# A change to a kernel

A Trainium2 kernel in raw Bass. Each change is traced through the code before it is run; then its result is given, and at the end why.

## The inputs

From the reference program:

~~~python
D_MODEL = 1024
BATCH = 1
SEQ = 1024
DEPTH = 2
DEC_BATCH = 1
DEC_SEQ = 64
PAST_LEN = 256
CHUNK = 64
MIX_W = D_MODEL
W_A = MIX_W // 2
W_B = MIX_W - W_A
HD_A = 64
N_HEADS_A = W_A // HD_A
N_KV_A = 2
N_IDX = 4
IDX_DIM = 64
MAX_TOPK = 256
HD_B = 128
N_HEADS_B = W_B // HD_B
Q_BLOCK = 128
ROPE_THETA = 10000.0
EPS = 1e-6
IDX_SCALE = (IDX_DIM ** -0.5) * (N_IDX ** -0.5)
IN_SIZES = (W_A, N_KV_A * HD_A, N_KV_A * HD_A, W_A,
            N_IDX * IDX_DIM, IDX_DIM, N_IDX,
            W_B, W_B, W_B, W_B)
IN_W = sum(IN_SIZES)
kernel_name = 'hymba_dsa_retention_stream_step'
_drawn_inputs = setup_inputs
def setup_inputs(seed: int = 0) -> dict:
    key = jax.random.key(seed)
    ks = jax.random.split(key, 16)
    f32 = jnp.float32
    D = D_MODEL
    return {
        'x_prompt': jax.random.normal(ks[0], (BATCH, SEQ, D), f32),
        'x_sample': jax.random.normal(ks[1], (DEC_BATCH, DEC_SEQ, D), f32),
        'cache_k_a': jax.random.normal(ks[2], (DEPTH, DEC_BATCH, PAST_LEN, N_KV_A, HD_A), f32),
        'cache_v_a': jax.random.normal(ks[3], (DEPTH, DEC_BATCH, PAST_LEN, N_KV_A, HD_A), f32),
        'cache_kidx_a': jax.random.normal(ks[4], (DEPTH, DEC_BATCH, PAST_LEN, IDX_DIM), f32),
        'state_s_b': 0.5 * jax.random.normal(ks[5], (DEPTH, DEC_BATCH, N_HEADS_B, HD_B, HD_B), f32),
        'c_prompt': jax.random.normal(ks[6], (BATCH, D), f32),
        'c_sample': jax.random.normal(ks[7], (DEC_BATCH, D), f32),
        'w_ada': 0.5 * (D ** -0.5) * jax.random.normal(ks[8], (DEPTH, D, 3 * D), f32),
        'b_ada': 0.02 * jax.random.normal(ks[9], (DEPTH, 3 * D), f32),
        'g_pre': 1.0 + 0.05 * jax.random.normal(ks[10], (DEPTH, D), f32),
        'w_in': (D ** -0.5) * jax.random.normal(ks[11], (DEPTH, D, IN_W), f32),
        'w_out': (MIX_W ** -0.5) * jax.random.normal(ks[12], (DEPTH, MIX_W, D), f32),
        'g_post': 1.0 + 0.05 * jax.random.normal(ks[13], (DEPTH, D), f32),
    }
def setup_inputs(seed=0):
    import zlib
    import numpy as np
    out = dict(_drawn_inputs(seed))
    spreads = {}
    factors = {}
    for name, (base, spread) in spreads.items():
        noise = np.random.default_rng([zlib.crc32(name.encode()), seed]).standard_normal(out[name].shape)
        drawn = base * np.exp(spread * noise) if base else spread * noise
        out[name] = __import__('jax').numpy.asarray(drawn.astype(out[name].dtype))
    for name, factor in factors.items():
        out[name] = (out[name] * factor).astype(out[name].dtype)
    return out
~~~

## The kernel

This version passes the check below. Parts that the changes do not touch are left out, as marked.

~~~python
from contextlib import ExitStack
import numpy as np
import concourse.bass as bass
from concourse import mybir
ALU = mybir.AluOpType
ACT = mybir.ActivationFunctionType
F32 = mybir.dt.float32
F32R = mybir.dt.float32r
BF16 = mybir.dt.bfloat16
I32 = mybir.dt.int32
P = 128
D = 1024
KT = D // P
DEPTH = 2
SEQ = 1024
DEC = 64
PAST = 256
PT_ = SEQ // P
NT = PT_ + 1
SAMPLE = PT_
CHUNK = 64
HD = 64
TURN_QUARTER = 2
QUARTERS = 4
NKV = 2
GROUP = 4
NHB = 4
TOPK = 256
TOPK_S = min(TOPK, (PAST + DEC) // 4)
EPS = 1e-6
ATT_SCALE = HD ** -0.5
# ... lines 32 to 41 left out
SAMPLE_KEYS = SEQ
KEY_BLOCKS = PT_ + PAST // P + 1
SAMPLE_BLOCK = KEY_BLOCKS - 1
NKEYS = KEY_BLOCKS * P
# ... lines 46 to 49 left out
COLUMN = {t: n for n, t in enumerate(ON_DVE + ON_ACT)}
# ... lines 51 to 55 left out
def lct(g):
    return g // (NCH * NT), g // NT % NCH, g % NT
def kind(g):
    return KIND[lct(g)[1]] if 0 <= g < STEPS else None
# ... lines 60 to 62 left out
        if kind(g) in kinds:
# ... lines 64 to 69 left out
GATES = ordinals(("gate",))
HILO = ordinals(("idx", "att"))
ROPE_STEPS = sorted(ROPE)
RET_STEPS = sorted(RET)
HILO_STEPS = sorted(HILO)
ATT_STEPS = sorted(ATT)
def blocks_of(t):
    return (0, t + 1) if t < SAMPLE else (PT_, KEY_BLOCKS - PT_)
def valid_keys(t):
    return (t + 1) * P if t < SAMPLE else PAST + DEC
def key_parts(n):
    return [(a, min(512, n - a)) for a in range(0, n, 512)]
# ... lines 82 to 132 left out
def has_cache_turn(i):
    return kind(i) in ("idx", "att") and lct(i)[2] == SAMPLE - 1
# ... lines 135 to 164 left out
ADA_QUOTA = {**{t: 4 for t in range(3, NT)},
             **{step_of(0, RET0, 1) + 2 * n: 4 for n in range(NHB * NT // 2 - 1)}}
def ada_slices(g):
    before = sum(n for k, n in ADA_QUOTA.items() if k < g)
# ... lines 169 to 193 left out
    turns, logits = ["vec"], []
# ... lines 195 to 229 left out
RAWS = 3
# ... lines 231 to 241 left out
    if kind(g) not in ("ret", "gate"):
# ... lines 243 to 261 left out
class Ring:
    def __init__(self, banks, at, full, taken):
        self.banks, self.at, self.full, self.taken = banks, at, full, taken
    def place(self, key):
        return self.at[key] % len(self.banks), self.at[key] // len(self.banks)
    def bank(self, key):
        return self.banks[self.place(key)[0]]
    def wait_free(self, eng, key):
        slot, turn = self.place(key)
        if turn:
            eng.wait_ge(self.taken[slot], turn)
    def wait_full(self, eng, key):
        slot, turn = self.place(key)
        eng.wait_ge(self.full[slot], turn + 1)
    def wait_taken(self, eng, key):
        slot, turn = self.place(key)
        eng.wait_ge(self.taken[slot], turn + 1)
    def filled(self, ins, key):
        ins.then_inc(self.full[self.place(key)[0]], 1)
    def take(self, ins, key):
        ins.then_inc(self.taken[self.place(key)[0]], 1)
class Stores:
    def __init__(self, sem):
        self.sem, self.issued = sem, 0
    def add(self, dma):
        dma.then_inc(self.sem, 16)
        self.issued += 16
    def wait(self, eng):
        if self.issued:
            eng.wait_ge(self.sem, self.issued)
def build(nc, x_prompt, x_sample, cache_k_a, cache_v_a, cache_kidx_a, state_s_b, c_prompt, c_sample,
# ... lines 293 to 296 left out
    with ExitStack() as ctx:
        def sb(name, shape, dt=F32):
            return ctx.enter_context(nc.sbuf_tensor(name, shape, dt))
        def sem(name):
            return ctx.enter_context(nc.semaphore(name))
        mixed_dram = nc.dram_tensor("mixed_dram", (NT, P, D), F32, kind="Internal").ap()
        gates_dram = nc.dram_tensor("gates_dram", (NT, P, 512), F32, kind="Internal").ap()
        x_dram = nc.dram_tensor("x_dram", (NT, P, D), F32, kind="Internal").ap()
# ... lines 305 to 309 left out
        keys_hi = sb("keys_hi", [P, NKEYS], F32R)
        keys_lo = sb("keys_lo", [P, NKEYS], F32R)
        queries = sb("queries", [P, 2, GROUP, P], F32R)
# ... lines 313 to 315 left out
        U = sb("U", [P, 6016])
        cos_b = sb("cos_b", [P, PT_, 64])
        sin_b = sb("sin_b", [P, PT_, 2, 64])
        ident = sb("ident", [P, P])
# ... lines 320 to 323 left out
        by_cos_sin = sb("by_cos_sin", [P, 640])
# ... lines 325 to 327 left out
        post_gate = sb("post_gate", [P, DEPTH, KT, 2])
# ... lines 329 to 338 left out
        minus_half = sb("minus_half", [P, 1])
        input_mean = sb("input_mean", [P, 2, 1])
# ... lines 341 to 346 stand in the diff
        qkT = U[:, 1920:2688].rearrange("p (s n) -> p s n", s=3)
        attm = U[:, 2688:2944].rearrange("p (s n) -> p s n", s=2)
        k_dec = U[:, 2944:3200].rearrange("p (s n) -> p s n", s=2)
        state = U[:, 3200:3584].rearrange("p (s n) -> p s n", s=3)
        state_in = U[:, 3584:3712]
        state_out = U[:, 3712:3968].rearrange("p (s n) -> p s n", s=2)
        found = U[:, 3968:4992].bitcast(BF16).rearrange("p (s n) -> p s n", s=2)
        above = U[:, 3968:4992]
        tested = [U[:, 5504:6016].bitcast(BF16), probsT_more[:, 0:512].bitcast(BF16)]
# ... lines 356 to 361 left out
        probs = [U[:, 0:1024], U[:, 1024:2048], U[:, 3456:4480], probs_last]
        values = U[:, 2048:2048 + 2 * KEY_BLOCKS * HD].rearrange("p (n b e) -> p n b e", n=2, e=HD)
        probsT = [part.rearrange("p (h n) -> p h n", h=2)
                  for part in (U[:, 4480:5504], *(probsT_more[:, a:a + 1024] for a in (0, 1024, 2048)))]
        out_T = U[:, 5504:5760]
        bn6 = probs_last[:, 512:548].rearrange("p (s n) -> p s n", n=6)
# ... lines 368 to 374 stand in the diff
        square_dump = rows[:, 0, :].bitcast(BF16)[:, 0:512]
        relu = [U[:, 4096:4608], U[:, 4608:5120], U[:, 5120:5632], probs_last[:, 0:512]]
        xt_slots = [U[:, 0:1024], U[:, 1024:2048], probsT_more[:, 2048:3072]]
# ... lines 378 to 380 left out
        xn_slots = [U[:, 2048:3072], U[:, 3072:4096], probsT_more[:, 0:1024]]
        mixed = [score[:, 3584:4096], score[:, 4096:4608]]
        gate_rows = [U[:, 4096:5120], probsT_more[:, 1024:2048]]
# ... lines 384 to 397 left out
        def bank(name):
            return ctx.enter_context(nc.psum_tensor(name, [P, 512], F32))
# ... lines 400 to 436 left out
        sample_summed = sem("sample_summed")
        rope_done = sem("rope_done")
# ... lines 439 to 446 stand in the diff
        logit_full = [sem(f"logit_full{n}") for n in range(RB)]
        logit_taken = [sem(f"logit_taken{n}") for n in range(RB)]
# ... lines 449 to 467 left out
        dve_done = sem("dve_done")
# ... lines 469 to 478 left out
        turns = Ring(turn_banks, TURN_AT, turn_full, turn_taken)
# ... lines 480 to 482 left out
        def turns_of(g):
            return idx_turns if kind(g) == "idx" else turns
        def ada_row(n):
# ... lines 486 to 491 stand in the diff
            return P if t < SAMPLE else DEC
        def x_slot(n):
# ... lines 494 to 504 left out
        def wait_x(eng, n):
            eng.wait_ge(x_landed[x_slot(n)], 16 * (len(x_before(n)) + 1))
# ... lines 507 to 525 left out
        def wait_keys_free(eng, g):
            n = HILO[g]
            last_use = n - n % NT - 2 if n % NT < SAMPLE else n - NT
            for m in {n - 2, last_use}:
                if m >= 0:
                    j = HILO_STEPS[m]
                    t = lct(j)[2]
# ... lines 533 to 538 stand in the diff
        block = ctx.enter_context(nc.Block())
        @block.sync
        def _(sp):
# ... lines 542 to 550 left out
            def load_raw(n):
# ... lines 552 to 554 left out
                dst = w_raw[:, n % RAWS, :]
# ... lines 556 to 564 left out
                elif KIND[c] == "att":
                    n_ = c - ATT0
                    sp.dma_start(dst[:, 0:256], src[:, 256 * n_:256 * (n_ + 1)]).then_inc(raw_landed[n % RAWS], 16)
# ... lines 568 to 595 left out
            for dst, src in ((cos_b, t_cos_b), (sin_b, t_sin_b), (causal, t_causal)):
                sp.dma_start(dst[:], src).then_inc(tables_landed, 16)
# ... lines 598 to 608 left out
            for i in range(-1, STEPS + 2):
# ... lines 610 to 619 left out
                if kind(i) in ("idx", "att"):
# ... lines 621 to 624 left out
                    if kind(i) == "idx":
                        dst = ki_prompt[l, 0, t * P:(t + 1) * P, :] if t < SAMPLE else ki_sample[l, 0]
                    else:
                        h = c - ATT0
                        dst = k_prompt[l, 0, t * P:(t + 1) * P, h, :] if t < SAMPLE else k_sample[l, 0, :, h, :]
                        blk = t if t < SAMPLE else SAMPLE_BLOCK
                        vdst = v_prompt[l, 0, t * P:(t + 1) * P, h, :] if t < SAMPLE else v_sample[l, 0, :, h, :]
                        value_stores.add(sp.dma_start(vdst, values[0:n, h, blk, :]))
# ... lines 633 to 641 stand in the diff
                          .then_inc(cache_landed, 16)
                    if kind(i + 1) == "att":
# ... lines 644 to 656 left out
                if kind(j) == "ret" and lct(j)[2] in (SAMPLE - 1, SAMPLE):
                    l, c, t = lct(j)
                    logits.wait_taken(sp, ("kv", j))
                    dst = s_prompt if t < SAMPLE else s_sample
# ... lines 661 to 700 left out
                if kind(i) == "out" and lct(i)[1] == OUT1:
# ... lines 702 to 704 left out
                    if l == DEPTH - 1:
                        dst = y_prompt[0, t * P:(t + 1) * P, :] if t < SAMPLE else y_sample[0]
                    else:
                        dst = x_dram[t] if t < SAMPLE else x_dram[t, 0:DEC, :]
# ... lines 709 to 729 left out
        def _(pe):
            def ada(bank_, grp, k, src):
                at = 32 * ((grp + k) % 4)
                nc.tensor.matmul(bank_[at:at + 32, :], silu_c[:, k, :], src, start=(k < 4), stop=(k >= 4),
                                 skip_group_check=True).then_inc(ada_used, 1)
            def ada_columns(out, row):
                for q in range(4):
                    ins = nc.tensor.matmul(out[:, 2 * q:2 * q + 2], row[:, q * P:(q + 1) * P], cols[:, 4, 0:2],
                                           start=True, stop=True, skip_group_check=True)
                return ins
            def turn(key, pieces, ring=turns):
                ring.wait_free(pe, key)
                for n, piece in enumerate(pieces):
                    ins = nc.tensor.transpose(ring.bank(key)[:, n * P:(n + 1) * P], piece, ident[:])
                ring.filled(ins, key)
# ... lines 745 to 770 left out
            def dot_keys(i, q):
# ... lines 772 to 775 left out
                ring = ring_of(g)
# ... lines 777 to 783 left out
                for h, p in heads:
                    ring.wait_free(pe, ("l", g, h, p))
# ... lines 786 to 817 left out
            def turn_back(g):
                pe.wait_ge(out_taken, out_ordinal(g) + 1)
                turn(("o", g), [out_T[:, b * P:(b + 1) * P] for b in (0, 1)])
# ... lines 821 to 829 stand in the diff
                if dots_at(g + 1, q):
                    dot_keys(g + 1, q)
                if kind(g) == "ret" and q == 1:
                    turns.wait_taken(pe, ("q", g))
                    qk = qkT[:, RET[g] % 3, :]
                    logits.wait_free(pe, ("att", g))
                    logits.filled(nc.tensor.matmul(logits.bank(("att", g))[:, 0:P], qk[:, P:2 * P], qk[:, 0:P],
                                                   start=True, stop=True), ("att", g))
# ... lines 838 to 849 left out
            def late(g):
# ... lines 851 to 855 left out
                logits.wait_taken(pe, ("att", g))
                ins = nc.tensor.matmul(out_bank[:, 0:P], attm[:, r % 2, :], rows[:, ROPE[g] % 4, 256:384],
                                       start=True, stop=(t == 0))
                if t:
                    if t == SAMPLE:
                        pe.wait_ge(state_landed, 16 * (r // NT + 1))
                        before = state_in
                    else:
                        logits.wait_taken(pe, ("kv", g - 1))
                        before = state[:, r % 3, :]
# ... lines 866 to 893 left out
            def turn_group(n):
                grp = FIRST_GROUPS[n]
                pe.wait_ge(ada_rows_ready, n + 1)
                ada_columns(out_bank[:, 8 * grp:8 * grp + 8], ada_rows[grp]).then_inc(ada_turned, 1)
# ... lines 898 to 906 left out
            for i in range(-1, STEPS + 2):
                for q in range(QUARTERS):
                    if i + 1 < STEPS:
                        project(i + 1, q)
                    if q == (2 if kind(i + 1) == "idx" else 1):
                        for a in ada_slices(i + 1):
                            pe.wait_ge(more_landed[a % ADA_SLOTS], 16 * (a // ADA_SLOTS + 1))
                        for a in ada_slices(i + 1):
                            l, grp, k = ADA_LATER[a]
                            if k == 0 and a:
                                pe.wait_ge(ada_copied, a // KT)
# ... lines 918 to 926 stand in the diff
                        late(i - 2)
                    if q == QUARTERS - 1 and mixed_turn(i):
                        l, t = mixed_turn(i)
                        for u in (0, 1):
                            pe.wait_ge(mixed_landed[u], 16 * (l * NT + t + 1))
                            turn(("mix", l, t, u), [mixed[u][:, b * P:(b + 1) * P] for b in range(4)])
                    middle(i - 1, q)
                    if q == TURN_QUARTER and kind(i) in ("idx", "ret", "att"):
                        pe.wait_ge(rope_done, ROPE[i] + 1)
                        src = turned[:, ROPE[i] % 2, :]
                        turn(("q", i), [src[:, 0:P], src[:, P:2 * P]] +
                             ([] if kind(i) == "ret" else
                              [src[:, 256:384]]), turns_of(i))
                    if q == TURN_QUARTER and has_cache_turn(i):
                        n = sum(1 for k in range(i + 1) if has_cache_turn(k))
                        pe.wait_ge(cache_landed, 32 * n)
                        turn(("cache", i), [cache_rows[:, b].rearrange("p s e -> p (s e)") for b in range(2)])
                for l, t in hidden_turns(i):
                    turn_hidden(l, t)
                if gate_spread(i):
                    l, s = gate_spread(i)
# ... lines 948 to 959 stand in the diff
                act.dma_start(dst[:], src).then_inc(rows_landed, 16)
            r = 0
# ... lines 962 to 977 left out
            def square(src, total, signal, value, dump):
                if squared:
                    act.wait_ge(*squared[-1])
                nc.scalar.activation(dump, src, ACT.Square, scale=D ** -0.5, accum_out=total).then_inc(signal, 1)
                squared.append((signal, value))
            def split_weights(s):
# ... lines 984 to 991 left out
                nc.scalar.activation(w_hi[:, s % WS, 0:w], w_raw[:, n % RAWS, 0:w], ACT.Copy).then_inc(w_hi_ready, 1)
            def split_hidden(l, t):
                if l:
                    act.wait_ge(proj_done, step_of(l - 1, OUT1, t) + 1)
                for u in (0, 1):
                    turns.wait_taken(act, ("h", l, t, u))
                    nc.scalar.activation(high_half(t, u), by_slice(xn(l, t)[:, u * 512:(u + 1) * 512], t),
                                         ACT.Copy).then_inc(h_hi_ready, 1)
            def take_projection(g):
# ... lines 1001 to 1003 left out
                if kind(g - 1) == "idx" and kind(g) == "ret":
                    act.wait_ge(proj_taken, g)
                if t == SAMPLE:
                    w = WIDTH[c]
# ... lines 1008 to 1013 stand in the diff
                    ro = ROPE[g]
                    if ro >= 4:
# ... lines 1016 to 1018 left out
                    dst = rows[:, ro % 4, :]
                if kind(g) == "idx":
# ... lines 1021 to 1026 left out
                elif kind(g) == "ret":
# ... lines 1028 to 1034 left out
                    nc.scalar.activation(dst[:, 0:384], src[:, 0:384], ACT.Copy).then_inc(proj_taken, 1)
                elif kind(g) == "gate":
                    n = GATES[g]
                    before = sum(1 for k in GATES if k < g and lct(k)[2] % 2 == t % 2)
                    if before:
                        act.wait_ge(gate_stored[t % 2], 16 * before)
                    nc.scalar.activation(gate_a[:, t % 2, :], src[:], ACT.Silu).then_inc(proj_taken, 1)
                elif kind(g) == "att":
                    blk = t if t < SAMPLE else SAMPLE_BLOCK
                    nc.scalar.activation(values[:, c - ATT0, blk, :], src[:, 320:384], ACT.Copy)
                    nc.scalar.activation(dst[:, 0:320], src[:, 0:320], ACT.Copy).then_inc(proj_taken, 1)
                else:
                    half = c - OUT0
                    if half == 0:
                        dst = y0[:, t, :]
                        if t == 0:
                            act.wait_ge(neg_ready, (ATT[g - 3] + 1) * GROUP)
                    else:
                        dst = y1[t % 2]
                        if t >= 2:
                            act.wait_ge(x_new, l * NT + t - 1)
                    if g == STEPS - 1:
                        square(src[:], squares[:, t, 0, half:half + 1], last_squared, 1, square_dump)
                        nc.scalar.activation(dst, src[:], ACT.Copy).then_inc(proj_taken, 1)
# ... lines 1059 to 1067 left out
            def take_turn(g):
                ring = turns_of(g)
                ring.wait_full(act, ("q", g))
                src = ring.bank(("q", g))
                if kind(g) == "ret":
# ... lines 1073 to 1075 left out
                    turns.take(nc.scalar.activation(qkT[:, r % 3, :], src[:, 0:256], ACT.Copy), ("q", g))
                    t = lct(g)[2]
                    which, h = 3 if t == SAMPLE else 2, lct(g)[1] - RET0
                    if r >= 2:
                        logits.wait_full(act, ("kv", RET_STEPS[r - 2]))
# ... lines 1081 to 1102 stand in the diff
                    key = ("p", g, h, p)
                    u = PART_AT[g, p]
# ... lines 1105 to 1107 left out
                    turns.take(nc.scalar.activation(probsT[2 * (u % 2) + h // 2][:, h % 2, 0:m], turns.bank(key)[:, 0:m],
                                                    ACT.Copy), key)
            def copy_out(g):
# ... lines 1111 to 1113 left out
                nc.scalar.activation(out_T[:], out_bank[:, 0:256], ACT.Copy).then_inc(out_taken, 1)
            def middle(g, q):
# ... lines 1116 to 1131 left out
                if n is not None:
# ... lines 1133 to 1137 left out
                    nc.scalar.activation(probs[n % 4][:, 0:w], probs[n % 4][:, 0:w], ACT.Exp,
                                         bias=neg_max[:, n % 4:n % 4 + 1], scale=ATT_SCALE,
                                         accum_out=row_sum[:, ATT[g] % 3, h:h + 1]).then_inc(probs_ready, 1)
            def test_bit(g):
                l, b = lct(g)[0], tested_bit(g)
                for t in ON_ACT:
# ... lines 1144 to 1151 left out
                    elif n == 1:
                        turns.wait_full(act, ("ada", EARLY_GROUPS[-1]))
                    col = COLUMN[t]
                    nc.scalar.activation(tested[n % 2][:, 0:valid_keys(t)], scores(t)[:, 0:valid_keys(t)], ACT.Sign,
                                         bias=cand[:, col:col + 1].bitcast(F32) if b else 0.0, scale=-1.0,
                                         accum_out=cnt[:, col:col + 1]).then_inc(tested_act, 1)
# ... lines 1158 to 1166 left out
            def copy_group(n):
                grp = FIRST_GROUPS[n]
                act.wait_ge(ada_used, KT * (n + 1))
                nc.scalar.activation(ada_rows[grp], ada_banks[grp][:], ACT.Copy).then_inc(ada_rows_ready, 1)
            def split_half(u):
                turns.wait_taken(act, ("h", 0, 0, u))
                nc.scalar.activation(high_half(0, u), by_slice(xn(0, 0)[:, u * 512:(u + 1) * 512], 0),
                                     ACT.Copy).then_inc(h_hi_ready, 1)
# ... lines 1175 to 1191 left out
            for i in range(-1, STEPS + 2):
                if i < 0:
                    split_hidden(0, 1)
# ... lines 1195 to 1201 stand in the diff
                        late(i - 2)
                        if 0 <= i < STEPS and tested_bit(i) is not None:
                            test_bit(i)
                    if q == QUARTERS - 1 and mixed_turn(i):
                        l, t = mixed_turn(i)
                        act.wait_ge(proj_done, step_of(l, OUT0 - 1, t) + 1)
                        for u in (0, 1):
                            key = ("mix", l, t, u)
                            turns.wait_full(act, key)
                            nc.scalar.activation(high_half(t, u), by_slice(turns.bank(key)[:], t),
                                                 ACT.Copy).then_inc(mix_hi_ready, 1)
# ... lines 1213 to 1224 left out
                if i + 1 < STEPS and ada_group(i + 1) is not None:
# ... lines 1226 to 1229 left out
                    if n:
                        turns.wait_full(act, ("ada", n - 1))
                    nc.scalar.activation(ada_row(n), spare[:], ACT.Copy).then_inc(ada_copied, 1)
# ... lines 1233 to 1260 left out
        def _(pool):
            def lower_weights(s):
# ... lines 1263 to 1266 left out
                nc.gpsimd.tensor_tensor(w_lo[:, s % WS, 0:w], w_raw[:, n % RAWS, 0:w],
                                        w_hi[:, s % WS, 0:w].bitcast(F32), ALU.subtract).then_inc(w_lo_ready, 1)
            def lower_hidden(l, t):
                for u in (0, 1):
# ... lines 1271 to 1276 stand in the diff
                n = roots[0]
                pool.wait_ge(means_ready, n + 1)
                nc.gpsimd.tensor_tensor(rstd[:, n % 2, lo:hi], means[:, n % 2, lo:hi],
                                        minus_half[:].to_broadcast([P, hi - lo]), ALU.pow).then_inc(rstd_ready, 1)
# ... lines 1281 to 1293 left out
            def input_diagonal(l, t):
# ... lines 1295 to 1297 left out
                nc.gpsimd.tensor_scalar(input_mean[:, s, :], q[:, 0:1], q[:, 1:2], EPS, ALU.add,
                                        ALU.add).then_inc(input_summed, 1)
# ... lines 1300 to 1329 left out
            for i in range(-1, STEPS + 2):
# ... lines 1331 to 1347 left out
                for s in late_slices(i + 1):
                    lower_weights(s)
# ... lines 1350 to 1355 stand in the diff
                if roots_ret(i - 1) is not None:
                    gate_retained(roots_ret(i - 1))
        @block.vector
        def _(dve):
            done = [0]
            last = [None]
            def do(ins):
                ins.then_inc(dve_done, 1)
                done[0] += 1
                last[0] = (dve_done, done[0])
                return done[0]
            def signal(ins, sem_, value):
                ins.then_inc(sem_, 1)
                last[0] = (sem_, value)
            def take(ring, ins, key):
                ring.take(ins, key)
                slot, turn = ring.place(key)
                last[0] = (ring.taken[slot], turn + 1)
            def fence():
                if last[0] is not None:
                    dve.wait_ge(*last[0])
# ... lines 1377 to 1392 left out
            def rope(g):
                l, c, t = lct(g)
                ro = ROPE[g]
                heads, half = (2, 64) if kind(g) == "ret" else (5, 32)
                w = heads * 2 * half
                at = t if t < SAMPLE else PAST // P
                cs = cos_b[:, at, 0:64:64 // half].unsqueeze(1).to_broadcast([P, heads * 2, half])
                sn = sin_b[:, at, :, 0:64:64 // half].unsqueeze(1).to_broadcast([P, heads, 2, half])
                src = rows[:, ro % 4, 0:w]
                if kind(g) == "idx":
                    src = proj[g % 2][:, 0:w]
# ... lines 1404 to 1409 stand in the diff
                                           src.rearrange("p (h n) -> p h n", n=half), cs, ALU.mult))
                ins = nc.vector.tensor_tensor(by_sin[:, 0:w].rearrange("p (h s n) -> p h s n", s=2, n=half),
                                              src.rearrange("p (h s n) -> p h s n", s=2, n=half)[:, :, ::-1, :], sn,
                                              ALU.mult)
                if kind(g) == "idx":
                    signal(ins, proj_taken, g + 1)
                else:
                    do(ins)
                if ro >= 2:
                    turns_of(ROPE_STEPS[ro - 2]).wait_full(dve, ("q", ROPE_STEPS[ro - 2]))
                    if keys_stored_before(g):
                        dve.wait_ge(key_stored[ro % 2], keys_stored_before(g))
                fence()
                if kind(g) != "ret":
                    do(nc.vector.tensor_tensor(turned[:, ro % 2, 320:384], by_cos[:, 256:320], by_sin[:, 256:320],
# ... lines 1425 to 1448 stand in the diff
                parts = key_parts(valid_keys(t))
                for h, p in dots_at(g + 1, q):
# ... lines 1451 to 1454 left out
                    src, acc = relu[n % RELUS][:, 0:m], dst[:, a:a + m]
                    if h == 0:
                        fence()
                        ins = nc.vector.tensor_scalar(acc, src, w, None, ALU.mult)
                    else:
                        dve.wait_ge(relu_used, weighed[p])
                        ins = nc.vector.scalar_tensor_tensor(acc, src, w, acc, ALU.mult, ALU.add)
# ... lines 1462 to 1498 left out
            def settle_bit(g):
# ... lines 1500 to 1502 left out
                for t in ON_ACT:
                    at, most = slice(COLUMN[t], COLUMN[t] + 1), float(valid_keys(t) - 2 * TOPK)
# ... lines 1505 to 1509 left out
                for t in ON_ACT:
                    at = slice(COLUMN[t], COLUMN[t] + 1)
                    if b == 0:
                        ins = nc.vector.tensor_scalar(cand[:, at], rej[:, at], 1 << 30, None, ALU.bitwise_xor)
                    else:
                        ins = nc.vector.scalar_tensor_tensor(cand[:, at], rej[:, at], bit >> 1, cand[:, at],
                                                             ALU.bitwise_xor, ALU.bitwise_xor)
                    signal(ins, bit_settled, tests_before(l, b, t) + 1)
            def settle_value(t):
                n = valid_keys(t)
                s, at = scores(t)[:, 0:n], cand[:, COLUMN[t]:COLUMN[t] + 1].bitcast(F32)
# ... lines 1521 to 1534 left out
            def finish_mask(t, sample_step):
                j = COLUMN[t]
                n = valid_keys(t)
                s, at = scores(t)[:, 0:n], cand[:, j:j + 1].bitcast(F32)
# ... lines 1539 to 1555 left out
            def retain(g):
# ... lines 1557 to 1562 left out
                logits.wait_full(dve, ("att", g))
                take(logits, nc.vector.scalar_tensor_tensor(attm[:, r % 2, :], logits.bank(("att", g))[:, 0:P],
                                                            cols[:, 1, h:h + 1], causal[:], ALU.mult, ALU.mult),
                     ("att", g))
# ... lines 1567 to 1570 left out
                else:
                    if t == SAMPLE:
                        dve.wait_ge(state_landed, 16 * (r // NT + 1))
                        before, keep = state_in, gamma ** DEC
                    else:
                        logits.wait_taken(dve, ("kv", g - 1))
                        before, keep = state[:, r % 3, :], gamma ** P
# ... lines 1578 to 1583 left out
                    ins = nc.vector.scalar_tensor_tensor(after, before, keep, kv, ALU.mult, ALU.add)
# ... lines 1585 to 1618 left out
            def finish_attention(g):
# ... lines 1620 to 1626 left out
                dst = att_out[:, n % 2, :]
# ... lines 1628 to 1685 left out
            def both(ap):
                return ap.to_broadcast([P, KT, 2])
            def modulate(l, src, a, what, dst):
                sums = src[:, 2 * a:2 * a + 2 * KT].rearrange("p (k s) -> p k s", s=2)
                return nc.vector.tensor_tensor(dst[:, l], sums, both(column(l, 0)[:, what * KT:(what + 1) * KT, :]), ALU.add)
            def modulate_group(n):
                l, grp = ADA_GROUPS[n]
                what, k = grp // 2, grp % 2 * 4
                key = ("ada", n)
# ... lines 1695 to 1702 stand in the diff
                    if ada_group(i) == len(ADA_GROUPS) - 1:
                        fence()
                        do(nc.vector.scalar_tensor_tensor(pre_scale[:, 1], pre_scale[:, 1], 1.0, both(column(1, 1)),
                                                          ALU.add, ALU.mult))
                        do(nc.vector.tensor_tensor(post_gate[:, 0], post_gate[:, 0], both(column(0, 2)), ALU.mult))
                        signal(nc.vector.tensor_tensor(post_gate[:, 1], post_gate[:, 1], both(column(1, 2)), ALU.mult),
# ... lines 1709 to 1715 left out
            def modulate_half(u):
                k = slice(4 * u, 4 * u + 4)
                dve.wait_ge(ada_turned, 2 * u + 2)
                for what, dst in ((0, pre_shift), (1, pre_scale)):
                    at = 16 * what + 8 * u
                    bias = column(0, 0)[:, what * KT + 4 * u:what * KT + 4 * u + 4, :].to_broadcast([P, 4, 2])
                    ins = nc.vector.tensor_tensor(dst[:, 0, k, :],
# ... lines 1723 to 1738 left out
            for i in range(-1, STEPS + 2):
# ... lines 1740 to 1755 left out
                half = len(passes_here) // 2
                if 0 <= j < STEPS and tested_bit(j) is not None:
                    settle_bit(j)
                for q in range(QUARTERS):
                    if q == 0 and kind(i) in ("idx", "ret", "att"):
                        rope(i)
                    if q == 0:
                        for n in kept + passes_here[:half]:
                            count_pass(n)
                    if q == 0 and last_residual(i):
                        add_residual(lct(i)[0] - 1, SAMPLE, unit)
# ... lines 1767 to 1772 stand in the diff
                        retain(j)
                    if kind(j) == "att":
                        row_maxima(j, q)
                    if att_step(i, q, BACK_SLOT) is not None:
# ... lines 1777 to 1786 stand in the diff
                    take_group(i)
                behind = passes_here[half:]
# ... lines 1789 to 1851 left out
~~~

## The check

Each version is built for the chip and then run in the instruction-level simulator with its race detector on. The run must end, and the outputs must be finite and agree with the reference within bounds. A version can fail by a data race, a semaphore race, a deadlock, NaN or inf, wrong values, a read of memory that it has not written, or a refusal by the build. The simulator fills memory that was never written with NaN and refuses most reads of bytes that still belong to an earlier tile.

## Change 1, to the kernel above

~~~diff
--- before.py
+++ after.py
@@ -341,6 +341,7 @@
         input_root = sb("input_root", [P, 2, 1])
         means = sb("means", [P, 2, 3])
         rstd = sb("rstd", [P, 2, 3])
+        ada_sums = sb("ada_sums", [P, 4, 2])
         squares = sb("squares", [P, NT + XLAG, 2, 2])
         o_raw = U[:, 0:768].rearrange("p (s n) -> p s n", s=6)
         gate_b = U[:, 768:1920].rearrange("p (s n) -> p s n", s=9)
@@ -368,7 +369,9 @@
         mean_var = probs_last[:, 548:560].rearrange("p (s n) -> p s n", n=2)
         by_cos, by_sin = by_cos_sin[:, 0:320], by_cos_sin[:, 320:640]
         sample_low = by_cos_sin[0:DEC, 0:512]
+        raw_turn = by_cos_sin[:, 0:384]
         cache_rows = U[:, 5760:6016].rearrange("p (b c e) -> p b c e", b=2, c=2)
+        cache_turn = U[:, 5760:6016]
         vec_rows = U[:, 5632:5760]
         gate_in = score[:, 2560:3072].rearrange("p (s n) -> p s n", s=2)
         att_out = score[:, 3072:3584].rearrange("p (s n) -> p s n", s=2)
@@ -439,8 +442,12 @@
         index_weights_ready = sem("index_weights_ready")
         turn_full = [sem(f"turn_full{n}") for n in range(RB)]
         turn_taken = [sem(f"turn_taken{n}") for n in range(RB)]
-        high_turned = sem("high_turned")
-        high_cached = sem("high_cached")
+        queries_high = sem("queries_high")
+        queries_split = sem("queries_split")
+        keys_high = sem("keys_high")
+        keys_split = sem("keys_split")
+        cache_high = sem("cache_high")
+        cache_split = sem("cache_split")
         first_quarter = sem("first_quarter")
         idx_turned = sem("idx_turned")
         idx_turn_taken = sem("idx_turn_taken")
@@ -486,6 +493,10 @@
             return ada_row_idx if n in EARLY_GROUPS else ada_row_ret
         def ring_of(g):
             return att_logits if kind(g) == "att" else logits
+        def cache_ordinal(g):
+            return sum(1 for k in range(g + 1) if has_cache_turn(k))
+        def splits_before(g):
+            return sum(1 for k in HILO if k < g)
         def hidden_half(l, t, u):
             return 2 * (l * NT + t) + u
         def tokens(t):
@@ -533,6 +544,11 @@
                     if kind(j) == "att" or t in SEARCHED:
                         held = valid_keys(t) if kind(j) == "idx" else blocks_of(t)[1] * P
                         ring_of(j).wait_full(eng, ("l", j, 3, len(key_parts(held)) - 1))
+        def wait_cache_free(eng, g):
+            if HILO[g] >= NT:
+                j = HILO_STEPS[HILO[g] - NT + 1]
+                n = valid_keys(SAMPLE) if kind(j) == "idx" else blocks_of(SAMPLE)[1] * P
+                ring_of(j).wait_full(eng, ("l", j, 3, len(key_parts(n)) - 1))
         def raw_value(n):
             return 16 * sum(2 if RAW[m][0] == "w" and KIND[RAW[m][1] // KT % NCH] == "att" else 1
                             for m in range(n % RAWS, n + 1, RAWS))
@@ -633,9 +649,8 @@
                     key_stores[ROPE[i] % 2].add(sp.dma_start(dst, src[0:n, :]))
                 if kind(i + 1) in ("idx", "att") and lct(i + 1)[2] == 2:
                     l, c, t = lct(i + 1)
-                    before = [k for k in range(i + 1) if has_cache_turn(k)]
-                    if before:
-                        turns.wait_full(sp, ("cache", before[-1]))
+                    if cache_ordinal(i):
+                        sp.wait_ge(cache_split, cache_ordinal(i))
                     src = cache_kidx_a[l, 0] if kind(i + 1) == "idx" else cache_k_a[l, 0, :, c - ATT0, :]
                     for copy in (0, 1):
                         sp.dma_start(cache_rows[:, :, copy, :], src.rearrange("(b p) e -> p b e", p=P))\
@@ -821,9 +836,10 @@
             def middle(g, q):
                 t = lct(g)[2]
                 if q == 0 and (kind(g) == "idx" and t in SEARCHED or kind(g) == "att"):
-                    turns_of(g).wait_taken(pe, ("q", g))
+                    pe.wait_ge(queries_split, HILO[g] + 1)
+                    pe.wait_ge(keys_split, HILO[g] + 1)
                     if t == SAMPLE:
-                        turns.wait_taken(pe, ("cache", g - 1))
+                        pe.wait_ge(cache_split, cache_ordinal(g))
                 values_first = q == QUARTERS - 1
                 if att_head(g + 1, q, TURN_SLOT) is not None and not values_first:
                     turn_probs(att_head(g + 1, q, TURN_SLOT), False)
@@ -918,9 +934,8 @@
                             ada(spare, grp, k, ada_more[:, a % ADA_SLOTS, :])
                     if q == group_quarter(i) and 0 <= i < STEPS and ada_group(i) is not None:
                         n = ada_group(i)
-                        turns.wait_free(pe, ("ada", n))
                         pe.wait_ge(ada_copied, n + 1)
-                        turns.filled(ada_columns(turns.bank(("ada", n))[:, 0:8], ada_row(n)), ("ada", n))
+                        turn(("ada", n), [ada_row(n)[:, b * P:(b + 1) * P] for b in range(4)])
                     if i == -1 and q == 1:
                         turn_hidden(0, 1)
                     if q == 0:
@@ -948,12 +963,7 @@
                     pe.wait_ge(mods_ready, 1)
                     for u in (0, 1):
                         key = ("gg", l, s, u)
-                        turns.wait_free(pe, key)
-                        for b in range(4):
-                            col = post_gate[:, l, 4 * u + b, s:s + 1].to_broadcast([P, P])
-                            ins = nc.tensor.matmul(turns.bank(key)[:, b * P:(b + 1) * P], col, ident[:],
-                                                   start=True, stop=True)
-                        turns.filled(ins, key)
+                        turn(key, [post_gate[:, l, 4 * u + b, s:s + 1].to_broadcast([P, P]) for b in range(4)])
         @block.scalar
         def _(act):
             for dst, src in ((ident, t_ident), (cols, t_cols)):
@@ -1008,6 +1018,9 @@
                     if g // NT:
                         act.wait_ge(sample_summed, g // NT)
                     act.wait_ge(rope_done, sum(1 for k in ROPE if k < g))
+                    if splits_before(g):
+                        act.wait_ge(queries_split, splits_before(g))
+                        act.wait_ge(keys_split, splits_before(g))
                     nc.scalar.activation(sample_low[:, 0:w], src[DEC:P, 0:w], ACT.Copy).then_inc(low_copied, 1)
                     act.wait_ge(sample_summed, g // NT + 1)
                 if kind(g) in ("idx", "ret", "att"):
@@ -1081,22 +1094,22 @@
                     nc.scalar.activation(k_dec[:, r % 2, :], turned[:, ROPE[g] % 2, P:2 * P], ACT.Copy,
                                          scale=cols[:, which, h:h + 1]).then_inc(k_dec_ready, 1)
                     return
-                t = lct(g)[2]
-                blk = t if t < SAMPLE else SAMPLE_BLOCK
+                n = HILO[g]
+                if n:
+                    act.wait_ge(queries_split, n)
+                    act.wait_ge(keys_split, n)
+                ring.take(nc.scalar.activation(raw_turn, src[:, 0:384], ACT.Copy), ("q", g))
+                ring.wait_taken(act, ("q", g))
                 wait_keys_free(act, g)
                 for half in (0, 1):
                     at = slice(HD * half, HD * half + HD)
-                    nc.scalar.activation(queries[at, HILO[g] % 2, half::2, :],
-                                         src[at, 0:256].rearrange("p (h n) -> p h n", n=P), ACT.Copy)
-                nc.scalar.activation(keys_hi[:, blk * P:(blk + 1) * P], src[:, 256:384], ACT.Copy).then_inc(high_turned, 1)
+                    ins = nc.scalar.activation(queries[at, n % 2, half::2, :],
+                                               raw_turn[at, 0:256].rearrange("p (h n) -> p h n", n=P), ACT.Copy)
+                ins.then_inc(queries_high, 1)
             def take_cache(g):
                 turns.wait_full(act, ("cache", g))
-                if HILO[g] >= NT:
-                    j = HILO_STEPS[HILO[g] - NT + 1]
-                    n = valid_keys(SAMPLE) if kind(j) == "idx" else blocks_of(SAMPLE)[1] * P
-                    ring_of(j).wait_full(act, ("l", j, 3, len(key_parts(n)) - 1))
-                nc.scalar.activation(keys_hi[:, SAMPLE_KEYS:SAMPLE_KEYS + PAST],
-                                     turns.bank(("cache", g))[:, 0:PAST], ACT.Copy).then_inc(high_cached, 1)
+                turns.take(nc.scalar.activation(cache_turn, turns.bank(("cache", g))[:, 0:PAST], ACT.Copy),
+                           ("cache", g))
             def take_probs(n):
                 g, h = head(n)
                 for p, (a, m) in enumerate(att_parts(g)):
@@ -1195,7 +1208,7 @@
                 if early_slice(i + 1) is not None:
                     split_weights(early_slice(i + 1))
                 for q in range(QUARTERS):
-                    if q == 2:
+                    if q == 1:
                         for s in late_slices(i + 1):
                             split_weights(s)
                     if q == 0:
@@ -1271,6 +1284,25 @@
                     pool.wait_ge(h_hi_ready, hidden_half(l, t, u) + 1)
                     nc.gpsimd.tensor_tensor(low_half(t, u), by_slice(xn(l, t)[:, u * 512:(u + 1) * 512], t),
                                             high_half(t, u).bitcast(F32), ALU.subtract).then_inc(h_lo_ready, 1)
+            def split_keys(g):
+                n, t = HILO[g], lct(g)[2]
+                blk = t if t < SAMPLE else SAMPLE_BLOCK
+                at = slice(blk * P, (blk + 1) * P)
+                turns_of(g).wait_taken(pool, ("q", g))
+                wait_keys_free(pool, g)
+                nc.gpsimd.tensor_copy(keys_hi[:, at], raw_turn[:, 256:384]).then_inc(keys_high, 1)
+                pool.wait_ge(keys_high, n + 1)
+                nc.gpsimd.tensor_tensor(keys_lo[:, at], raw_turn[:, 256:384], keys_hi[:, at].bitcast(F32),
+                                        ALU.subtract).then_inc(keys_split, 1)
+            def split_cache(g):
+                n = cache_ordinal(g)
+                at = slice(SAMPLE_KEYS, SAMPLE_KEYS + PAST)
+                turns.wait_taken(pool, ("cache", g))
+                wait_cache_free(pool, g)
+                nc.gpsimd.tensor_copy(keys_hi[:, at], cache_turn).then_inc(cache_high, 1)
+                pool.wait_ge(cache_high, n)
+                nc.gpsimd.tensor_tensor(keys_lo[:, at], cache_turn, keys_hi[:, at].bitcast(F32),
+                                        ALU.subtract).then_inc(cache_split, 1)
             roots = [0]
             ret_units = []
             def take_roots(lo, hi):
@@ -1350,6 +1382,10 @@
                 for l, t in hidden_turns(i - 1):
                     if l == 0 and i >= 0:
                         lower_hidden(l, t)
+                if kind(i) in ("idx", "att"):
+                    split_keys(i)
+                if has_cache_turn(i):
+                    split_cache(i)
                 if roots_ret(i) is not None:
                     ret_units.append(roots[0])
                     take_roots(0, 3)
@@ -1404,6 +1440,8 @@
                     dve.wait_ge(index_weights_ready, l * NT + t + 1)
                 else:
                     dve.wait_ge(proj_taken, g + 1)
+                if splits_before(g):
+                    dve.wait_ge(keys_split, splits_before(g))
                 if ro:
                     dve.wait_ge(rope_done, ro)
                 do(nc.vector.tensor_tensor(by_cos[:, 0:w].rearrange("p (h n) -> p h n", n=half),
@@ -1425,24 +1463,17 @@
                                                ALU.add))
                 signal(nc.vector.tensor_tensor(turned[:, ro % 2, 0:w], by_cos[:, 0:w], by_sin[:, 0:w], ALU.add),
                        rope_done, ro + 1)
-            def lower_turned(g):
-                ring, t = turns_of(g), lct(g)[2]
-                blk = t if t < SAMPLE else SAMPLE_BLOCK
-                at = slice(blk * P, (blk + 1) * P)
-                src = ring.bank(("q", g))
-                dve.wait_ge(high_turned, HILO[g] + 1)
+            def lower_queries(g):
+                n = HILO[g]
+                dve.wait_ge(queries_high, n + 1)
                 for half in (0, 1):
                     have, other = (slice(HD * h, HD * h + HD) for h in (half, 1 - half))
-                    do(nc.vector.tensor_tensor(queries[other, HILO[g] % 2, half::2, :],
-                                               src[have, 0:256].rearrange("p (h n) -> p h n", n=P),
-                                               queries[have, HILO[g] % 2, half::2, :].bitcast(F32), ALU.subtract))
-                take(ring, nc.vector.tensor_tensor(keys_lo[:, at], src[:, 256:384], keys_hi[:, at].bitcast(F32),
-                                                   ALU.subtract), ("q", g))
-            def lower_cache(g):
-                at = slice(SAMPLE_KEYS, SAMPLE_KEYS + PAST)
-                dve.wait_ge(high_cached, sum(1 for k in range(g + 1) if has_cache_turn(k)))
-                take(turns, nc.vector.tensor_tensor(keys_lo[:, at], turns.bank(("cache", g))[:, 0:PAST],
-                                                    keys_hi[:, at].bitcast(F32), ALU.subtract), ("cache", g))
+                    ins = nc.vector.tensor_tensor(queries[other, n % 2, half::2, :],
+                                                  raw_turn[have, 0:256].rearrange("p (h n) -> p h n", n=P),
+                                                  queries[have, n % 2, half::2, :].bitcast(F32), ALU.subtract)
+                    if half == 0:
+                        do(ins)
+                signal(ins, queries_split, n + 1)
             def weigh_relus(g, q):
                 t = lct(g)[2]
                 dst = scores(t)
@@ -1695,8 +1726,12 @@
                 dst = (pre_shift, pre_scale, post_gate)[what][:, l, k:k + 4, :]
                 bias = column(l, 0)[:, what * KT + k:what * KT + k + 4, :].to_broadcast([P, 4, 2])
                 turns.wait_full(dve, key)
-                take(turns, nc.vector.tensor_tensor(dst, turns.bank(key)[:, 0:8].rearrange("p (k s) -> p k s", s=2),
-                                                    bias, ALU.add), key)
+                fence()
+                take(turns, nc.vector.tensor_reduce(
+                    ada_sums[:], turns.bank(key)[:].rearrange("p (k g n) -> p k n g", g=4, n=32)[:, :, 0:2, :],
+                    mybir.AxisListType.X, ALU.add), key)
+                fence()
+                do(nc.vector.tensor_tensor(dst, ada_sums[:], bias, ALU.add))
             def take_group(i):
                 if 0 <= i < STEPS and ada_group(i) is not None:
                     modulate_group(ada_group(i))
@@ -1767,6 +1802,8 @@
                     if i >= 0 and kind(i) == "idx" and q < 2:
                         for l, t in hidden_turns(i - 1):
                             take_hidden(l, t, (q,))
+                    if q == TURN_QUARTER and kind(i) == "idx":
+                        lower_queries(i)
                     if kind(j) == "idx":
                         weigh_relus(j, q)
                     if kind(j) == "ret" and q == 1:
@@ -1777,10 +1814,8 @@
                         finish_attention(att_step(i, q, BACK_SLOT))
                     if q == 2 and kind(i - 2) == "ret":
                         measure_retained(i - 2)
-                    if q == TURN_QUARTER and kind(i) in ("idx", "att"):
-                        lower_turned(i)
-                    if q == TURN_QUARTER and has_cache_turn(i):
-                        lower_cache(i)
+                if kind(i) == "att":
+                    lower_queries(i)
                 if mixed_turn(i):
                     lower_mixed(*mixed_turn(i))
                 if kind(i) == "idx":
~~~

### Trace

1. The hunks, in order.
- `ada_sums` is a new SBUF tile [P,4,2] in fp32, 32 bytes per partition.
- `raw_turn` aliases `by_cos_sin[:, 0:384]`, over `by_cos`, `by_sin` and `sample_low`. `cache_turn` aliases U[5760:6016], the bytes of `cache_rows`.
- Two semaphores go and six come: queries, keys and cache, each high and split.
- New helpers: `cache_ordinal`, `splits_before`, `wait_cache_free`.
- SP's cache load waits on `cache_split`.
- PE `middle` waits on the split semaphores. The "ada" and "gg" turns go through `turn`.
- ACT `take_projection` gains waits. `take_turn` and `take_cache` now copy PSUM to SBUF. Late weight splits move from q 2 to q 1.
- Pool gains `split_keys` and `split_cache`.
- DVE `rope` gains a wait, `lower_queries` replaces `lower_turned`/`lower_cache`, and `modulate_group` gains a reduce.

2. Does ACT overwrite `by_cos` while `rope` still reads it? `take_turn(g)` first does `ring.wait_full(act, ("q", g))`. PE issued those transposes only after `pe.wait_ge(rope_done, ROPE[i] + 1)`, which sits on rope's last add over `by_cos` and `by_sin`. The earlier add over columns 256:320 precedes it on the same FIFO engine. Ordered.

3. Does anything rewrite `raw_turn` while it is being read? It has three readers: ACT (query highs), DVE (query lows) and Pool (keys).
- HILO step 0: ACT writes, and `ring.wait_taken(act, ...)` holds its own read until the copy has completed.
- HILO step 1: `act.wait_ge(queries_split, 1)` and `keys_split` 1 cover DVE and Pool, and ACT's own read precedes DVE's through `queries_high`.
- Next rope: `dve.wait_ge(keys_split, splits_before(g))` covers Pool. DVE's own reads come earlier in its queue and waited on `queries_high`, so ACT's reads are finished too.
- A ret step after nine idx steps waits for 9, a value that has been produced.

4. `sample_low` is written for t = 8. At g = 8, `splits_before` is 8 (steps 0 to 7), and both waits precede the copy. After it, `act.wait_ge(sample_summed, g // NT + 1)` holds ACT, so a later `raw_turn` write follows the sum's read. No data overlap remains here.

5. Can those waits at g = 8 lock up? `queries_split` 8 needs `lower_queries(7)`, which needs `take_turn(7)` on ACT. PE finishes `project(8, 3)` in iteration 7's last quarter, while `take_turn(7)` belongs to quarter 2, so taking projection 8 should follow it. The call sites are left out. For att, `lower_queries(i)` stands after the quarter loop on DVE. Were the sample sum earlier in DVE's iteration, a cycle would close, but those lines are left out as well. No printed line shows one.

6. Pool side: `split_keys(i)` waits on ACT's take, then on `wait_keys_free`, which asks for the logits of HILO n−2 and of the previous section. For n = 9, n % NT = 0 gives `last_use` = 7 and n−2 = 7, so {7}. For n = 17, they are 15 and 8. PE makes step i−1's logits in iteration i, so n−2 does not depend on step i. Pool's preceding `lower_weights` needs ACT's split in q 1 of the same iteration, now ahead of the turn quarter. Whether the moved split can wait on a later PE quarter depends on `split_weights` lines left out.

7. Are Pool's operands legal? `raw_turn`, `cache_turn`, `keys_hi` and `keys_lo` are all SBUF. The Trainium skill's PSUM page forbids GpSimd any PSUM access, and ACT's copy to SBUF satisfies that. The Pool read of `keys_hi` after its own write is held by `pool.wait_ge(keys_high, n + 1)`. The F32R output dtype of `tensor_copy` gives the high part, and the subtraction takes whatever remains.

8. PE's consumption: for step g, `queries_split` and `keys_split` must reach HILO[g]+1. Both count one per HILO step, from one engine each. In `lower_queries` only the second half signals, after the first on DVE. For t = SAMPLE, `cache_ordinal(g)` counts g−1's turn: value 1 for idx, 2 for the first att. Pool's `split_cache` increments once per turn. The counts agree.

9. Query buffers: ACT writes `queries[..., n % 2, ...]` after `wait_keys_free`, so PE has finished n−2. DVE writes the other partitions of the same heads after `queries_high`. Its two inputs both start at `have` (0 or 64), so they share a quadrant, and the Vector hang condition does not arise.

10. Does the cache copy overwrite rows before they are turned? `take_cache` waits full on both PE transposes, then writes `cache_turn`. SP reloads only after `cache_split`. With `cache_ordinal(i)` = 1 at the first att load, the Pool read of idx's cache is over. U[5760:6016] also lies under `tested[0]`, columns 5504:6016. ACT writes that in `test_bit`, and Pool is now a reader. The sample's dots wait on `cache_split`, and ACT's relus of those dots and the scores behind the search follow from them. The first search step and the waits inside `test_bit` are left out, so this order is supported but not fully printed.

11. `wait_cache_free` at HILO[g] = 16: j = HILO_STEPS[8], the idx sample, last logit part. It is the same condition that was inside `take_cache`, now on the engine that writes the keys. ACT no longer writes keys, so the move is complete.

12. "ada" turn: four 128-column transposes fill the 512 columns, column 128k + 32g + n holding row 32g + n. The view `"p (k g n) -> p k n g"` with n 0:2, reduced over g, yields [P,4,2]. The matmuls write at `32 * ((grp + k) % 4)`, so four partial groups are summed. Before, `cols[:, 4, 0:2]` did that sum. Its contents are left out, though rows 32g + s fit the 32-row placement. Every bank byte read is written by the transposes. `fence()` stands before and after the reduce, so `ada_sums` is neither overwritten early nor read stale. The last `do` sets `last`, and the closing `fence()` before the `pre_scale` scaling waits for it.

13. "gg": `transpose` gives in.T @ ident with a broadcast column. The old matmul had the same column as lhsT and ident as rhs. Both give out[m, n] = gate[n]. `turn` keeps the `wait_free` and `filled` pair.

14. Ring counts: each key still has one fill and one take. PE's next fill of a slot waits on the earlier take, so no wait can be met by a foreign increment. "ada" and "cache" keep their ring positions.

15. Weighing. No printed line shows a fault. The candidates are a lock through the moved weight split or the att sample wait (steps 5, 6) and the `tested[0]` overlap (step 10), all resting on omitted lines. The riskiest new access is `raw_turn` over `by_cos`, closed by `dve.wait_ge(keys_split, splits_before(g))` with ACT's two split waits. The forecast is that the check passes.

Verdict before the run: it passes the check (chance of passing: 72 in 100).

### Result

The version failed with a data race.

~~~text
RaceCondition: Single-core race (core 0)
WRITE(by_cos_sin) without proper synchronization with prior op READ(by_cos_sin) which is DVE instruction #35, but this WRITE is only synchronized with DVE instructions through #34.
Prior Instruction I-17681 : DVE TensorTensor wait:S[queries_high]>=1 out=[dt.float32r@queries_set+65536:[[1024, 64], [256, 2], [1, 128]]] in=[dt.float32@by_cos_sin_set:[[640, 64], [1, 256]], dt.float32@queries_set:[[1024, 64], [256, 2], [1, 128]]] op=AluOpType.subtract  update:S[dve_done]++1
Current Instruction I-17686 : DVE TensorTensor wait:S[rope_done]>=1 out=[dt.float32@by_cos_sin_set:[[640, 128], [1, 320]]] in=[dt.float32@proj1_set:[[512, 128], [1, 320]], dt.float32@cos_b_set+64:[[512, 128], [0, 10], [2, 32]]] op=AluOpType.mult  update:S[dve_done]++1
~~~

## Trying a fix

The current WRITE is `rope`'s first multiply of a later step: it fills `by_cos` in `by_cos_sin` and carries `rope_done`>=1. The prior READ, DVE #35, waits on `queries_high`>=1, increments `dve_done` and writes `queries` from partition 64 (65536 = 64*1024): the `half == 0` subtract of `lower_queries`, reading `raw_turn`, an alias of the same bytes. `rope_done` comes from the rope add issued before that subtract, and `keys_split` follows only Pool's reads. Neither covers #35, so the write is synchronized only through #34. Step 3 took DVE queue order for that cover. The new `keys_split` guard in `rope` needs a partner: `queries_split`, which the second subtract raises, covers both reads. `rope` is the place, since it issues the overwrite; ACT's two overwrites already wait on both counts.

~~~diff
--- before.py
+++ after.py
@@ -1443,4 +1443,5 @@
                 if splits_before(g):
                     dve.wait_ge(keys_split, splits_before(g))
+                    dve.wait_ge(queries_split, splits_before(g))
                 if ro:
                     dve.wait_ge(rope_done, ro)
~~~

Every step counted by `splits_before(g)` has had its `lower_queries` issued earlier in DVE's program, in the idx turn quarter or after the att quarters, so the count is reachable and the wait depends on no later DVE work. Both subtracts are then finished before `by_cos` is rewritten. No space is added. What remains is a second fault hidden by this early stop: the `tested[0]` overlap, the moved weight split or the att sample wait. Chance of passing: 77 in 100.

The patched version passed the check.

The run confirms that the added wait cures the race and that no further fault under the check stood behind it; the patched version was not run on a chip. The wait holds DVE before `rope`'s first multiply until the preceding `lower_queries` has finished, and keeps the rest of the change. The hunks passed together, so none is proven alone.

## Why change 1 failed

The rule for DVE is that a write needs a wait or an explicit drain covering the earlier read, even when both are DVE's own; issue order alone does not count for them under the check. Before the change, `lower_turned` read PSUM, so in the printed lines the adds of `rope` were the last DVE readers of these columns, and `dve.wait_ge(rope_done, ro)` covered them. The Trainium skill's VectorE page measures stale reads after writes without a semaphore; harm from this write after a read stays open.

The trace in hindsight. Step 3 failed. It closed the next rope with "DVE's own reads come earlier in its queue", taking issue order on DVE for completion order.

Printed code pointed the other way: `if ro: dve.wait_ge(rope_done, ro)` makes DVE wait on its own earlier add before it rewrites `by_cos`, and `fence()` does the same elsewhere. Listing what `rope(1)` waits for before that write gives `index_weights_ready` 2, `keys_split` 1 and `rope_done` 1, none of them raised by `lower_queries(0)`. The `queries_split` wait that step 3 cites stands on ACT, ahead of ACT's write of `raw_turn`, and does not hold DVE's earlier write of `by_cos`.

Step 15 therefore named the right memory and closed it with waits that leave DVE's own reads open. The lock-ups doubted in steps 5 and 6 and the overlap in step 10 were not faults under the check: the patched version keeps those lines and passes.

To carry over. When a scratch tile gets a new reader, even one on the engine that rewrites it, check that the rewrite comes behind a wait that covers that reader's completion. A wait for an instruction of another engine covers it only where that instruction is itself ordered after the reader's completion, and a wait for an older instruction of the reader's own engine does not cover it.
